# A change to a kernel

A Trainium2 kernel in raw Bass for eight cores. Each change is traced through the code before it is run; then its result is given, and at the end why.

## The inputs

From the reference program:

~~~python
D_MODEL = 2048
BATCH = 16
SEQ = 256
DEPTH = 1
DEC_BATCH = 8
DEC_SEQ = 1024
PAST_LEN = 512
GRID_W = 64
N_HEADS = 16
N_KV_HEADS = 4
HEAD_DIM = 128
ROPE_THETA = 10000.0
Q_BLOCK = 128
N_RET_HEADS = 8
RET_KEY_DIM = 128
RET_VAL_DIM = 256
RET_CHUNK = 128
D_FF = ((8 * D_MODEL // 3 + 255) // 256) * 256
EPS = 1e-6
ATTN_Q = N_HEADS * HEAD_DIM
ATTN_KV = N_KV_HEADS * HEAD_DIM
RET_QK = N_RET_HEADS * RET_KEY_DIM
RET_V = N_RET_HEADS * RET_VAL_DIM
IN_SPLITS = (ATTN_Q, ATTN_KV, ATTN_KV, RET_QK, RET_QK, RET_V, RET_V, D_MODEL, D_MODEL)
IN_OFFSETS = tuple(sum(IN_SPLITS[:i + 1]) for i in range(len(IN_SPLITS) - 1))
N_IN = sum(IN_SPLITS)
kernel_name = 'hybrid_gqa_retention_prefix_dit_step'
def setup_inputs(seed: int = 0) -> dict:
    key = jax.random.key(seed)
    ks = jax.random.split(key, 32)
    f32 = jnp.float32
    def nrm(k, shape, scale):
        return jax.random.normal(k, shape, f32) * scale
    base_decay = jnp.log(2.0 ** (5.0 + jnp.arange(N_RET_HEADS, dtype=f32)) - 1.0)
    return {
        'x_prompt': nrm(ks[0], (BATCH, SEQ, D_MODEL), 1.0),
        'x_sample': nrm(ks[1], (DEC_BATCH, DEC_SEQ, D_MODEL), 1.0),
        'cache_attn_k': nrm(ks[2], (DEC_BATCH, DEPTH, PAST_LEN, N_KV_HEADS, HEAD_DIM), 1.0),
        'cache_attn_v': nrm(ks[3], (DEC_BATCH, DEPTH, PAST_LEN, N_KV_HEADS, HEAD_DIM), 1.0),
        'state_ret_fwd': nrm(ks[4], (DEC_BATCH, DEPTH, N_RET_HEADS, RET_KEY_DIM, RET_VAL_DIM), 0.5),
        'state_ret_bwd': nrm(ks[5], (DEC_BATCH, DEPTH, N_RET_HEADS, RET_KEY_DIM, RET_VAL_DIM), 0.5),
        'c': nrm(ks[6], (DEC_BATCH, D_MODEL), 1.0),
        'c_ctx': nrm(ks[7], (D_MODEL,), 1.0),
        'norm_attn': 1.0 + nrm(ks[8], (DEPTH, D_MODEL), 0.01),
        'norm_ffn': 1.0 + nrm(ks[9], (DEPTH, D_MODEL), 0.01),
        'w_mod': nrm(ks[10], (DEPTH, D_MODEL, 6 * D_MODEL), 0.5 * D_MODEL ** -0.5),
        'b_mod': nrm(ks[11], (DEPTH, 6 * D_MODEL), 0.01),
        'w_in': nrm(ks[12], (DEPTH, D_MODEL, N_IN), D_MODEL ** -0.5),
        'q_norm': 1.0 + nrm(ks[13], (DEPTH, HEAD_DIM), 0.01),
        'k_norm': 1.0 + nrm(ks[14], (DEPTH, HEAD_DIM), 0.01),
        'ret_decay_fwd': base_decay[None, :] + nrm(ks[15], (DEPTH, N_RET_HEADS), 0.01),
        'ret_decay_bwd': base_decay[None, :] + nrm(ks[16], (DEPTH, N_RET_HEADS), 0.01),
        'ret_norm': 1.0 + nrm(ks[17], (DEPTH, RET_V), 0.01),
        'w_branch_attn': nrm(ks[18], (DEPTH, ATTN_Q, D_MODEL), ATTN_Q ** -0.5),
        'w_branch_ret': nrm(ks[19], (DEPTH, RET_V, D_MODEL), RET_V ** -0.5),
        'w_out': nrm(ks[20], (DEPTH, D_MODEL, D_MODEL), D_MODEL ** -0.5),
        'w_ffn_gate': nrm(ks[21], (DEPTH, D_MODEL, D_FF), D_MODEL ** -0.5),
        'w_ffn_up': nrm(ks[22], (DEPTH, D_MODEL, D_FF), D_MODEL ** -0.5),
        'w_ffn_down': nrm(ks[23], (DEPTH, D_FF, D_MODEL), D_FF ** -0.5),
        'final_norm': 1.0 + nrm(ks[24], (D_MODEL,), 0.01),
    }
~~~

## The kernel

This version passes the check below. Parts that the changes do not touch are left out, as marked.

~~~python
import math
import bisect
from contextlib import ExitStack
import numpy as np
import concourse.bass as bass
import concourse.mybir as mybir
# ... lines 7 to 12 stand in the diff
DFF = 5632
NIN = 13312
EPS = 1e-6
NTOK = 1536
NSLOT = 4
STOP = 99
SLOTE = 4096
# ... lines 20 to 26 stand in the diff
    t += [(0, 16, 5120 + 256 * i, 256) for i in range(32)]
    return t
def w_in_index(c0):
# ... lines 30 to 33 left out
    return 28 + (c0 - 5120) // 256
TILES = {
    "w_mod": [(0, 16, 256 * i, 256) for i in range(48)],
# ... lines 37 to 46 stand in the diff
    for (_, nk, _, nc_) in TILES[name]:
        offs.append(o)
        o += 128 * nk * nc_
    return offs, o
def pack_weight(name, W):
    W = np.asarray(W, dtype=np.float32)
    offs, total = tile_offsets(name)
    out = np.empty((total,), np.float32)
    for (r0, nk, c0, nc_), o in zip(TILES[name], offs):
        blk = W[r0:r0 + nk * 128, c0:c0 + nc_].reshape(nk, 128, nc_).transpose(1, 0, 2)
        out[o:o + 128 * nk * nc_] = blk.reshape(-1)
    return out
class Buf:
    __slots__ = ("name", "last_w", "readers", "excl", "by_eng")
    def __init__(self, name="", excl=False):
        self.name = name
        self.last_w = None
        self.readers = []
        self.excl = excl
        self.by_eng = {}
# ... lines 67 to 74 left out
        self.last = None
class Op:
    __slots__ = ("eng", "fn", "deps", "signal", "cnt", "dsem", "dval", "is_dma", "epoch", "idx", "cdep")
    def __init__(self, eng, fn, epoch, idx):
# ... lines 79 to 84 left out
        self.dsem = None
# ... lines 86 to 98 left out
class Kern:
    ENGS = ("pe", "act", "dve", "pool", "sp")
    def __init__(self, nc, stack):
# ... lines 102 to 104 left out
        self.sem = {e: stack.enter_context(nc.semaphore("s_" + e)) for e in self.ENGS}
# ... lines 106 to 118 left out
    def dsem(self, name, group=False, exempt=False):
        d = DSem(self.stack.enter_context(self.nc.semaphore("d_" + name)), name, group, exempt)
        self.dsems.append(d)
        return d
    def _adddep(self, op, d):
# ... lines 124 to 131 left out
        if d.is_dma:
            if op.is_dma and d.dsem is op.dsem and d.dsem.group:
# ... lines 134 to 177 left out
    def dma(self, queue, fn, dsem, reads=(), writes=(), is_out=False, bar=False):
# ... lines 179 to 181 left out
        o.dsem = dsem
        dsem.n += 1
        o.dval = 16 * dsem.n
        dsem.last = o
# ... lines 186 to 190 left out
    def flush(self):
# ... lines 192 to 198 left out
        for e in self.ENGS:
            h = self.h[e]
            known = self.known[e]
            for o in self.pending[e]:
                need = {}
                for d in o.deps:
                    if d.is_dma:
                        key, val = d.dsem.h, (16 * d.dsem.n if d.dsem.group else d.dval)
# ... lines 207 to 216 left out
                if o.is_dma:
                    ins.then_inc(o.dsem.h, 16)
# ... lines 219 to 221 left out
    def barrier(self):
        fin = {}
        for e in ("pe", "act", "dve", "pool"):
            o = self.lastop[e]
            if o is not None and not o.is_dma and o.epoch == self.epoch:
                o.signal = True
                fin[e] = o
        self.finals[self.epoch] = fin
        deps = list(fin.values())
        for d in self.dsems:
            if not d.exempt and d.last is not None:
                deps.append(d.last)
        self.flush()
        self.epoch += 1
        self.bar_deps = deps
        self.bar_pending = {"pe", "act", "dve", "sp"}
    def finish(self):
# ... lines 239 to 241 left out
        for o in self.out_dmas:
            if fin.get(o.dsem.h, 0) < o.dval:
                fin[o.dsem.h] = o.dval
        for key, val in fin.items():
            h.wait_ge(key, val)
def build():
    nc = bass.Bass("TRN2", target_bir_lowering=False)
    def din(name, shape):
        return nc.dram_tensor(name, list(shape), F32, kind="ExternalInput").ap()
    def dout(name, shape):
        return nc.dram_tensor(name, list(shape), F32, kind="ExternalOutput").ap()
    x_d = din("x", [NTOK, D])
# ... lines 254 to 258 left out
    ctab_d = din("ctab", [128, NCT])
# ... lines 260 to 264 left out
    def wt(nm, idx):
        (_, nk, _, nc_) = TILES[nm][idx]
        o = woffs[nm][idx]
# ... lines 268 to 273 stand in the diff
    nsf_d = dout("nsf", [2, 8, 128, 256])
    nsb_d = dout("nsb", [2, 8, 128, 256])
    with ExitStack() as st0:
        K = Kern(nc, st0)
        uniq = [0]
        def sbt(st, name, shape, dt):
            uniq[0] += 1
            return st.enter_context(nc.sbuf_tensor(f"sb_{name}_{uniq[0]}", list(shape), dt))
        def MM(out, lhsT, rhs, start, stop, reads, writes):
            K.op("pe", lambda: nc.tensor.matmul(out, lhsT=lhsT, rhs=rhs, start=start, stop=stop), reads, writes)
        def TRP(out, in_, ident, reads, writes):
            K.op("pe", lambda: nc.tensor.transpose(out, in_, ident), reads, writes)
        def ACT(out, in_, func, reads, writes, scale=1.0, bias=0.0, accum_out=None):
            if accum_out is None:
                K.op("act", lambda: nc.scalar.activation(out=out, in_=in_, func=func, bias=bias, scale=scale), reads, writes)
            else:
                K.op("act", lambda: nc.scalar.activation(out=out, in_=in_, func=func, bias=bias, scale=scale, accum_out=accum_out), reads, writes)
        def TS(out, in0, s1, s2, op0, op1, reads, writes):
            if s2 is None:
                K.op("dve", lambda: nc.vector.tensor_scalar(out=out, in0=in0, scalar1=s1, scalar2=None, op0=op0), reads, writes)
            else:
                K.op("dve", lambda: nc.vector.tensor_scalar(out=out, in0=in0, scalar1=s1, scalar2=s2, op0=op0, op1=op1), reads, writes)
        def TT(out, in0, in1, op, reads, writes):
            K.op("dve", lambda: nc.vector.tensor_tensor(out=out, in0=in0, in1=in1, op=op), reads, writes)
        def STT(out, in0, scalar, in1, op0, op1, reads, writes):
            K.op("dve", lambda: nc.vector.scalar_tensor_tensor(out=out, in0=in0, scalar=scalar, in1=in1, op0=op0, op1=op1), reads, writes)
        def CPV(out, in_, reads, writes):
            K.op("dve", lambda: nc.vector.tensor_copy(out=out, in_=in_), reads, writes)
        def CPA(out, in_, reads, writes):
            K.op("act", lambda: nc.scalar.copy(out=out, in_=in_), reads, writes)
# ... lines 304 to 310 stand in the diff
        sct = sbt(st0, "sct", [128, 16, 2], BF16)
# ... lines 312 to 324 stand in the diff
        cb = Buf("const")
        csem = K.dsem("const", group=True)
# ... lines 327 to 338 stand in the diff
                i = rot["mm"] % 4
            elif group == "mm2":
                i = (0, 1, 5)[rot["mm2"] % 3]
            elif group == "bo":
                i = 2 + rot["bo"] % 2
            elif group == "aux":
                i = 4 + rot["aux"] % 2
            else:
                i = 6 + rot["tr"] % 2
            rot[group] += 1
            return pbk[i], pbb[i]
        def wload(parts):
            s = rot["w"] % NSLOT
            rot["w"] += 1
            for src, off in parts:
                ne = src.shape[1]
                DMA("pool", wsl[s][:, off:off + ne], src, wsem[s], [], [wbuf[s]])
            return wsl[s], wbuf[s]
        def wview(slot, off, nk, ncol):
            return slot[:, off:off + nk * ncol].rearrange("p (k n) -> p k n", k=nk)
# ... lines 359 to 365 stand in the diff
        if STOP <= -5:
            K.finish()
# ... lines 368 to 383 left out
        mb2 = Buf("mod2")
        modq = list(range(48 if STOP >= 0 else 0))
        def mod_step(n=1, bk_=None):
            for _ in range(n):
# ... lines 388 to 390 left out
                slot, wb = wload([(wt("w_mod", cblk), 0)])
                wv = wview(slot, 0, 16, 256)
# ... lines 393 to 402 left out
        def mod_flush():
            mod_step(len(modq))
            if not gsf_done[0]:
# ... lines 406 to 411 stand in the diff
                return
            k_ = min(n, 16 - (48 - len(modq)))
# ... lines 414 to 419 left out
        def col(t3, j, w):
            return t3[:, j, w:w + 1]
# ... lines 422 to 430 left out
        for seg in SEGS:
            if STOP < 1 or (STOP < 5 and seg["name"] == "P"):
                continue
            tok0, ntok, w, latent = seg["tok0"], seg["ntok"], seg["w"], seg["latent"]
# ... lines 435 to 441 stand in the diff
                with ExitStack() as st1:
                    xsl = [sbt(st1, f"xsl{i}", [128, D], F32) for i in range(2)]
                    xn = [sbt(st1, f"xn{i}", [128, D], BF16) for i in range(2)]
# ... lines 445 to 450 left out
                    def p1_A(t):
                        s = t % 2
                        DMA("sp", xsl[s][:], x_d[tok0 + t * 128: tok0 + (t + 1) * 128, :], xsem[s], [], [xb[s]])
# ... lines 454 to 485 left out
                K.barrier()
# ... lines 487 to 494 left out
                def acc_fm(bk, bkb, ncols, lhs_fn, rhs_fn, nk, reads_fn):
                    for k in range(nk):
                        MM(bk[:, 0:ncols], lhs_fn(k), rhs_fn(k), k == 0, k == nk - 1, reads_fn(k), [bkb])
                with ExitStack() as st2:
                  if STOP >= 2:
# ... lines 500 to 506 left out
                      t1_ = [sbt(st2, f"t1{i}", [128, 512], F32) for i in range(2)]
                      t2_ = [sbt(st2, f"t2{i}", [128, 512], F32) for i in range(2)]
                      nrm_i = [0]
# ... lines 510 to 515 stand in the diff
                          vout = sbt(st2, "vout", [128, 4, 512], F32)
                      kTb = [[Buf() for _ in range(12)] for _ in range(4)]
                      vb = [[Buf() for _ in range(2)] for _ in range(12)]
# ... lines 519 to 521 left out
                      rdb = [Buf(), Buf()]
                      pTb = [Buf() for _ in range(3)]
                      cksem = cvsem
                      def qk_norm_A(bk, bkb, normcol):
# ... lines 526 to 528 left out
                          sqt, rst, knt = sqt_[pi], rst_[pi], knt_[pi]
                          sqb, rsb, knb = sqb_[pi], rsb_[pi], knb_[pi]
# ... lines 531 to 536 left out
                      def qk_norm_B(pi, dst, dstbufs, tokc0, is_k_out=None):
                          n = 512
                          knt, t1, t2 = knt_[pi], t1_[pi], t2_[pi]
                          knb, t1b, t2b = knb_[pi], t1b_[pi], t2b_[pi]
# ... lines 541 to 548 stand in the diff
                              if is_k_out is not None:
                                  g = is_k_out
                                  tb_, tbb = bank("tr")
# ... lines 552 to 597 left out
                      if not latent:
                          DMA("sp", nk_d.rearrange("(t p) c -> p t c", p=128), kout[:], osem, [koutb], [], is_out=True)
# ... lines 600 to 611 left out
                      if not latent:
                          DMA("sp", nv_d.rearrange("(t p) c -> p t c", p=128), vout[:], osem, [voutb], [], is_out=True)
                      if latent:
                          DMA("pool", vall[:, 8:12, :], cv_d.rearrange("(c p) n -> p c n", p=128), cksem, [],
                              [vb[8 + c][jj] for c in range(4) for jj in range(2)], bar=True)
                          for c in range(4):
                              DMA("sp", cks[:], ck_d[c * 128:(c + 1) * 128, :], xsem[0], [], [ckb])
# ... lines 619 to 645 left out
                      def q_attn(g, j):
                          if True:
# ... lines 648 to 661 left out
                              for idx in range(len(steps)):
                                  hl, q0, qn, i, kc, nkc, un = steps[idx]
                                  if idx + 2 < len(steps):
                                      emit_st(idx + 2)
                                  ob, obb = obanks[un % 2]
# ... lines 667 to 671 left out
                                  MM(db[:, 0:qn], onesb[:], p_[:, 0:qn], i == 0, i == nkc - 1, [cb, pTb[idx % 3]], [dbb])
                                  if i == nkc - 1:
                                      head = 4 * g + hl
# ... lines 675 to 682 stand in the diff
                      q_proj_chain(*qtiles[0])
                      for qi_, (g, j) in enumerate(qtiles):
# ... lines 685 to 687 left out
                K.barrier()
                with ExitStack() as st3:
                  if STOP >= 3:
                      def two(name, shape, dt):
                          return [sbt(st3, f"{name}{i}", shape, dt) for i in range(2)]
# ... lines 693 to 705 left out
                      Sfb = sbt(st3, "Sfb", [128, 8, 256], BF16)
                      Sbb = sbt(st3, "Sbb", [128, 8, 256], BF16)
# ... lines 708 to 713 stand in the diff
                          if n is None:
                              return [Buf(), Buf()]
                          return [[Buf() for _ in range(n)] for _ in range(2)]
# ... lines 717 to 719 left out
                      sgb = [[[Buf() for _ in range(2)] for _ in range(2)] for _ in range(2)]
# ... lines 721 to 793 left out
                      def chain_gen(h):
                          pp = h % 2
                          for si, (c0, ncs) in enumerate(seg["seqs"]):
                              Sf, Sfx = S32[2 * si], S32b[2 * si]
                              Sb_, Sbx = S32[2 * si + 1], S32b[2 * si + 1]
                              if latent:
                                  DMA("sp", Sf[:], sf_d[h, :, :], ssem[2 * si], [], [Sfx])
                                  DMA("sp", Sb_[:], sb_d[h, :, :], ssem[2 * si + 1], [], [Sbx])
# ... lines 802 to 819 left out
                              if not latent:
                                  DMA("sp", nsf_d[si, h, :, :], Sf[:], ssem[2 * si], [Sfx], [], is_out=True)
                                  DMA("sp", nsb_d[si, h, :, :], Sb_[:], ssem[2 * si + 1], [Sbx], [], is_out=True)
# ... lines 823 to 851 left out
                          def tailB_fn(cp):
                              tb_, tbb = bank("tr")
                              tpv = tb_[:].bitcast(BF16)
                              for e2 in range(2):
                                  for e in range(2):
                                      TRP(tpv[:, (2 * e2 + e) * 128:(2 * e2 + e + 1) * 128], ont[e2][:, e * 128:(e + 1) * 128], identb[:],
                                          [onb[e2], cb], [tbb])
# ... lines 859 to 867 stand in the diff
                              nxt_ = head_fn(cp + 1) if cp + 1 < ncp else None
                              tailA_fn(cur, cp)
                              yield
# ... lines 871 to 876 stand in the diff
                      for h in range(8):
                          nxt = proj_gen(h + 1) if h + 1 < 8 else None
                          for _ in chain_gen(h):
# ... lines 880 to 882 left out
                          if nxt is not None:
# ... lines 884 to 1047 stand in the diff
def _const_table():
    ct = np.zeros((128, NCT), np.float32)
# ... lines 1050 to 1081 left out
def kernel(x_prompt, x_sample, cache_attn_k, cache_attn_v, state_ret_fwd, state_ret_bwd, c, c_ctx,
# ... lines 1083 to 1085 left out
    x_prompt, x_sample = f(x_prompt), f(x_sample)
    ctab = _const_table()
# ... lines 1088 to 1094 stand in the diff
        "w_u": pack_weight("w_u", w_ffn_up[0]), "w_d": pack_weight("w_d", w_ffn_down[0]),
    }
# ... lines 1097 to 1139 left out
~~~

## The check

Each version is built for the chip and then run in the instruction-level simulator with its race detector on. The run must end, and the outputs must be finite and agree with the reference within bounds. A version can fail by a data race, a semaphore race, a deadlock, NaN or inf, wrong values, a read of memory that it has not written, or a refusal by the build. The simulator fills memory that was never written with NaN and refuses most reads of bytes that still belong to an earlier tile.

## Change 1, to the kernel above

~~~diff
--- before.py
+++ after.py
@@ -7,6 +7,7 @@
 from concourse.bass_utils import run_bass_kernel_spmd
 F32 = mybir.dt.float32
 BF16 = mybir.dt.bfloat16
+I32 = mybir.dt.int32
 AF = mybir.ActivationFunctionType
 ALU = mybir.AluOpType
 D = 2048
@@ -20,7 +21,6 @@
 PC_BMOD, PC_NA, PC_NF, PC_FN, PC_RN, PC_C, PC_CC, PC_QN, PC_KN, PC_DF, PC_DB, NPC = 0, 96, 112, 128, 144, 160, 176, 192, 193, 194, 202, 210
 CT_ID, CT_RM, CT_DF, CT_MF, CT_DB, CT_MB, CT_I2, CT_XF, CT_XB, CT_ZF, CT_ZB, CT_COS, CT_SIN, NCT = (
     0, 128, 256, 384, 512, 640, 768, 896, 1024, 1152, 1153, 1154, 2178, 3202)
-FFN_GROUPS = [(0, 5), (5, 5), (10, 4), (14, 4), (18, 4)]
 def _w_in_tiles():
     t = [(0, 16, 256 * i, 256) for i in range(12)]
     t += [(0, 16, 3072 + 128 * i, 128) for i in range(16)]
@@ -37,10 +37,10 @@
     "w_in": _w_in_tiles(),
     "w_ba": [(0, 16, 256 * i, 256) for i in range(8)],
     "w_br": [(0, 16, 256 * i, 256) for i in range(8)],
-    "w_out": [(0, 16, 256 * i, 256) for i in range(8)],
+    "w_out": [(1024 * kc, 8, 512 * n, 512) for n in range(4) for kc in range(2)],
     "w_g": [(0, 16, 256 * i, 256) for i in range(22)],
     "w_u": [(0, 16, 256 * i, 256) for i in range(22)],
-    "w_d": [(256 * tl0, 2 * ntl, 256 * cgo, 256) for (tl0, ntl) in FFN_GROUPS for cgo in range(8)],
+    "w_d": [(1024 * kc, 8 if kc < 5 else 4, 512 * n, 512) for n in range(4) for kc in range(6)],
 }
 def tile_offsets(name):
     offs, o = [], 0
@@ -268,6 +268,10 @@
         return wflat[nm][o:o + 128 * nk * nc_].rearrange("(p e) -> p e", p=128)
     def win_t(c0):
         return wt("w_in", w_in_index(c0))
+    fnr_d = din("fnr", [D])
+    oas_d = nc.dram_tensor("oas", [16, 128, NTOK], BF16, kind="Internal").ap()
+    ors_d = nc.dram_tensor("ors", [16, 128, NTOK], BF16, kind="Internal").ap()
+    grow_d = nc.dram_tensor("grow", [4, D], F32, kind="Internal").ap()
     y_d = dout("y", [NTOK, D])
     nk_d = dout("nk", [512, 512])
     nv_d = dout("nv", [512, 512])
@@ -304,7 +308,7 @@
         def DMA(queue, out, in_, dsem, reads, writes, is_out=False, bar=False):
             eng = nc.sync if queue == "sp" else nc.gpsimd
             K.dma(queue, lambda: eng.dma_start(out=out, in_=in_), dsem, reads, writes, is_out=is_out, bar=bar)
-        ctab = sbt(st0, "ctab", [128, NCT], F32)
+        ctab = sbt(st0, "ctab", [128, CT_COS], F32)
         pcol = sbt(st0, "pcol", [128, NPC], F32)
         identb = sbt(st0, "identb", [128, 128], BF16)
         onesb = sbt(st0, "onesb", [128, 128], BF16)
@@ -312,13 +316,13 @@
         modt = sbt(st0, "modt", [128, 96, 2], F32)
         gsa = sbt(st0, "gsa", [128, 16, 2], F32)
         gsf = sbt(st0, "gsf", [128, 16, 2], F32)
+        gT = sbt(st0, "gT", [64, 128], F32)
+        gstage = sbt(st0, "gstage", [128, 4, 16], F32)
         lg = sbt(st0, "lg", [128, 16], F32)
         gch = sbt(st0, "gch", [128, 16], F32)
         zt = sbt(st0, "zt", [128, 16], F32)
         tmp16 = sbt(st0, "tmp16", [128, 16], F32)
         wsl = [sbt(st0, f"wsl{i}", [128, SLOTE], BF16) for i in range(NSLOT)]
-        oaT = sbt(st0, "oaT", [128, 16, 1024], BF16)
-        orT = sbt(st0, "orT", [128, 16, 1024], BF16)
         pbk = [st0.enter_context(nc.psum_tensor(f"pbk{i}", [128, 512], F32)) for i in range(8)]
         pbb = [Buf(f"pbk{i}", excl=True) for i in range(8)]
         ident = ctab[:, CT_ID:CT_ID + 128]
@@ -327,12 +331,21 @@
         mb = Buf("mod")
         wbuf = [Buf(f"w{i}") for i in range(NSLOT)]
         wsem = [K.dsem(f"w{i}", exempt=True) for i in range(NSLOT)]
-        oab = [[Buf() for _ in range(2)] for _ in range(16)]
-        orb = [[Buf() for _ in range(8)] for _ in range(16)]
+        oasb = [[Buf() for _ in range(3)] for _ in range(16)]
+        orsb = [[Buf() for _ in range(3)] for _ in range(16)]
+        growb = Buf()
+        oaS = [sbt(st0, f"oaS{i}", [128, 512], BF16) for i in range(2)]
+        oaSb = [Buf(), Buf()]
+        spsem = [K.dsem(f"sp{i}") for i in range(4)]
+        ldsem = [K.dsem("ldo"), K.dsem("ldr")]
+        grsem = K.dsem("grow")
+        bcsem = [K.dsem("bc0"), K.dsem("bc1")]
         osem = K.dsem("out")
         xsem = [K.dsem("x0"), K.dsem("x1")]
+        x4sem = [K.dsem(f"x4{i}") for i in range(4)]
         ssem = [K.dsem(f"st{i}") for i in range(4)]
         cvsem = K.dsem("cv")
+        csnsem = K.dsem("csn")
         rot = {"mm": 0, "aux": 0, "tr": 0, "w": 0, "mm2": 0, "bo": 0}
         def bank(group):
             if group == "mm":
@@ -359,7 +372,7 @@
         def rstd_from(dst, src, n, reads, writes):
             ACT(dst, src, AF.Ln, reads, writes, scale=1.0 / n, bias=EPS)
             ACT(dst, dst, AF.Exp, writes, writes, scale=-0.5)
-        DMA("sp", ctab[:], ctab_d[:, :], csem, [], [cb])
+        DMA("sp", ctab[:], ctab_d[:, 0:CT_COS], csem, [], [cb])
         DMA("sp", pcol[:], pcols_d[:, :], csem, [], [cb])
         K.op("dve", lambda: nc.vector.memset(onesb[:], 1.0), [], [cb])
         CPA(identb[:], ident, [cb], [cb])
@@ -406,6 +419,14 @@
                 gsf_done[0] = True
                 for w in range(2):
                     STT(gsf[:, :, w], modt[:, 64:80, w], 1.0, pcol[:, PC_NF:PC_NF + 16], ALU.add, ALU.mult, [mb2, cb], [mb2])
+                for w in range(2):
+                    for gi, c0 in ((0, 32), (1, 80)):
+                        gsrc = gstage[:, 2 * w + gi, :]
+                        TS(gsrc, modt[:, c0:c0 + 16, w], 0.5 if gi == 0 else 1.0, None, ALU.mult, None, [mb2], [mb2])
+                tb_, tbb = bank("tr")
+                TRP(tb_[0:64, 0:128], gstage[:].rearrange("p g k -> p (g k)"), ident, [mb2, cb], [tbb])
+                CPV(gT[:], tb_[0:64, 0:128], [tbb], [mb2])
+                DMA("sp", grow_d.rearrange("g (k p) -> (g k) p", p=128), gT[:], grsem, [mb2], [growb])
         gsa_done = [False]
         def mod_first(n):
             if gsa_done[0]:
@@ -435,7 +456,7 @@
             ntile = ntok // 128
             nblk = ntok // 512
             with ExitStack() as stS:
-                hT = sbt(stS, "hT", [128, 16, 1024], BF16)
+                hT = sbt(stS, "hT", [128, 16, ntok], BF16)
                 hTb = [[Buf() for _ in range(16)] for _ in range(8)]
                 def hreads(k, nb):
                     return [hTb[4 * nb + i][k] for i in range(4)]
@@ -510,6 +531,9 @@
                       pT = [sbt(st2, f"pT{i}", [128, 512], BF16) for i in range(3)]
                       rdt = [sbt(st2, f"rdt{i}", [128, 512], F32) for i in range(2)]
                       if latent:
+                          csn = sbt(st2, "csn", [128, 2, 1024], F32)
+                          csb = Buf()
+                          DMA("sp", csn[:], ctab_d[:, CT_COS:CT_COS + 2048].rearrange("p (a t) -> p a t", a=2), csnsem, [], [csb], bar=True)
                           cks = sbt(st2, "cks", [128, 512], F32)
                       else:
                           kout = sbt(st2, "kout", [128, 4, 512], F32)
@@ -541,8 +565,8 @@
                           if latent:
                               ab2, abb2 = bank("aux")
                               MM(ab2[:, 0:n], ctab[:, CT_RM:CT_RM + 128], knt[:], True, True, [knb, cb], [abb2])
-                              TT(t1[:], knt[:], ctab[:, CT_COS + tokc0:CT_COS + tokc0 + n], ALU.mult, [knb, cb], [t1b])
-                              TT(t2[:], ab2[:, 0:n], ctab[:, CT_SIN + tokc0:CT_SIN + tokc0 + n], ALU.mult, [abb2, cb], [t2b])
+                              TT(t1[:], knt[:], csn[:, 0, tokc0:tokc0 + n], ALU.mult, [knb, csb], [t1b])
+                              TT(t2[:], ab2[:, 0:n], csn[:, 1, tokc0:tokc0 + n], ALU.mult, [abb2, csb], [t2b])
                               TT(dst, t1[:], t2[:], ALU.add, [t1b, t2b], dstbufs)
                           else:
                               CPA(dst, knt[:], [knb], dstbufs)
@@ -675,8 +699,10 @@
                                       rd_ = rdt[un % 2]
                                       K.op("dve", lambda db=db, qn=qn, rd_=rd_: nc.vector.reciprocal(out=rd_[:, 0:qn], in_=db[:, 0:qn]),
                                            [dbb], [rdb[un % 2]])
-                                      TT(oaT[:, head, q0:q0 + qn], ob[:, 0:qn], rd_[:, 0:qn], ALU.mult, [obb, rdb[un % 2]],
-                                         [oab[head][q0 // 512]])
+                                      os_, osb = oaS[un % 2], oaSb[un % 2]
+                                      TT(os_[:, 0:qn], ob[:, 0:qn], rd_[:, 0:qn], ALU.mult, [obb, rdb[un % 2]], [osb])
+                                      DMA("sp", oas_d[head, :, tok0 + q0:tok0 + q0 + qn], os_[:, 0:qn], spsem[un % 2], [osb],
+                                          [oasb[head][(tok0 + q0) // 512]])
                               if latent:
                                   mod_step(1)
                       qtiles = [(g, j) for g in range(4) for j in range(2)]
@@ -708,6 +734,8 @@
                       S32 = [sbt(st3, f"S32_{i}", [128, 256], F32) for i in range(4)]
                       sc = [sbt(st3, f"sc{i}", [128, 512], BF16) for i in range(2)]
                       ont = [sbt(st3, f"ont{i}", [128, 256], BF16) for i in range(2)]
+                      orS = two("orS", [128, 2, 1024], BF16)
+                      orSb = [Buf(), Buf()]
                       st6 = sbt(st3, "st6", [128, 2, 6], F32)
                       mv = sbt(st3, "mv", [128, 2, 4], F32)
                       def twob(n=None):
@@ -859,9 +887,9 @@
                               for e2 in range(2):
                                   c = cp * 2 + e2
                                   for e in range(2):
-                                      STT(orT[:, 2 * h + e, c * 128:(c + 1) * 128], tpv[:, (2 * e2 + e) * 128:(2 * e2 + e + 1) * 128],
+                                      STT(orS[pp][:, e, c * 128:(c + 1) * 128], tpv[:, (2 * e2 + e) * 128:(2 * e2 + e + 1) * 128],
                                           pcol[:, PC_RN + 2 * h + e:PC_RN + 2 * h + e + 1], sgT[pp][:, e, c * 128:(c + 1) * 128],
-                                          ALU.mult, ALU.mult, [tbb, cb, sgb[pp][e][c // 4]], [orb[2 * h + e][c]])
+                                          ALU.mult, ALU.mult, [tbb, cb, sgb[pp][e][c // 4]], [orSb[pp]])
                           ncp = nchunk // 2
                           cur = head_fn(0)
                           for cp in range(ncp):
@@ -871,6 +899,9 @@
                               tailB_fn(cp)
                               yield
                               cur = nxt_
+                          for e in range(2):
+                              DMA("sp", ors_d[2 * h + e, :, tok0:tok0 + ntok], orS[pp][:, e, 0:ntok], spsem[2 + pp], [orSb[pp]],
+                                  [orsb[2 * h + e][(tok0 + i * 512) // 512] for i in range(nblk)])
                       g0 = proj_gen(0)
                       for _ in g0:
                           pass
@@ -884,164 +915,153 @@
                               for _ in nxt:
                                   pass
                 K.barrier()
-            with ExitStack() as st4:
-              if STOP >= 4:
-                  xT = sbt(st4, "xT", [128, 16, 512], F32)
-                  hB = sbt(st4, "hB", [128, 16, 512], BF16)
-                  mT = sbt(st4, "mT", [128, 16, 512], BF16)
-                  iot = [sbt(st4, f"iot{i}", [128, D], F32) for i in range(2)]
-                  tA = sbt(st4, "tA", [128, 2, 512], F32)
-                  sgu = [sbt(st4, f"sgu{i}", [128, 2, 512], BF16) for i in range(2)]
-                  sga, sgr = sgu[0], sgu[1]
-                  rs4 = sbt(st4, "rs4", [128, 512], F32)
-                  tmpf2 = [sbt(st4, f"tmpf{i}", [128, 512], F32) for i in range(2)]
-                  tB = tmpf2[0]
-                  sq4 = [sbt(st4, f"sq4_{i}", [128, 512], BF16) for i in range(2)]
-                  xTb = [Buf() for _ in range(16)]
-                  hBb = [Buf() for _ in range(16)]
-                  mTb = [Buf() for _ in range(16)]
-                  iob = [Buf(), Buf()]
-                  rsb4 = Buf()
-                  tmpb2 = [Buf(), Buf()]
-                  tBb = tmpb2[0]
-                  tAb = [Buf(), Buf()]
-                  sgub = [Buf(), Buf()]
-                  sgab, sgrb = sgub[0], sgub[1]
-                  sq4b = [Buf(), Buf()]
-                  sqi = [0]
-                  ioi = [0]
-                  def sumsq_sq(j):
-                      s = sqi[0] % 2
-                      sqi[0] += 1
-                      ACT(sq4[s][:], xT[:, j, :], AF.Square, [xTb[j]], [sq4b[s]])
-                      return s
-                  def sumsq_mm(s, first, last, ssbk, ssbb):
-                      MM(ssbk[:], onesb[:], sq4[s][:], first, last, [sq4b[s], cb], [ssbb])
-                  def sumsq_chunk(j, first, last, ssbk, ssbb):
-                      sumsq_mm(sumsq_sq(j), first, last, ssbk, ssbb)
-                  mod_flush()
-                  for tb in range(nblk):
-                      t0 = tok0 + tb * 512
-                      l0 = tb * 512
-                      for t in range(4):
-                          s = ioi[0] % 2
-                          ioi[0] += 1
-                          DMA("sp", iot[s][:], x_d[t0 + t * 128: t0 + (t + 1) * 128, :], xsem[s], [], [iob[s]])
-                          for k4 in range(4):
-                              tb_, tbb = bank("tr")
-                              for kk in range(4):
-                                  k = k4 * 4 + kk
-                                  TRP(tb_[:, kk * 128:(kk + 1) * 128], iot[s][:, k * 128:(k + 1) * 128], ident, [iob[s], cb], [tbb])
-                              dst = xT[:, k4 * 4:(k4 + 1) * 4, t * 128:(t + 1) * 128]
-                              src = tb_[:].rearrange("p (k t) -> p k t", k=4)
-                              if k4 % 2 == 0:
-                                  CPA(dst, src, [tbb], [xTb[k4 * 4 + i] for i in range(4)])
-                              else:
-                                  CPV(dst, src, [tbb], [xTb[k4 * 4 + i] for i in range(4)])
-                      ssbk, ssbb = pbk[5], pbb[5]
-                      for j in range(16):
-                          sumsq_chunk(j, j == 0, j == 15, ssbk, ssbb)
-                      rstd_from(rs4[:], ssbk[:], D, [ssbb], [rsb4])
-                      for j in range(16):
-                          STT(tmpf2[j % 2][:], xT[:, j, :], col(gsa, j, w), rs4[:], ALU.mult, ALU.mult, [xTb[j], mb, rsb4], [tmpb2[j % 2]])
-                          ACT(hB[:, j, :], tmpf2[j % 2][:], AF.Identity, [tmpb2[j % 2], mb], [hBb[j]], bias=col(modt, j, w))
-                      for cg in range(8):
-                          slot, wb = wload([(win_t(9216 + 256 * cg), 0)])
+                with ExitStack() as st4:
+                      reg = sbt(st4, "reg", [128, 44, 512], BF16)
+                      mT = sbt(st4, "mT", [128, 16, 512], BF16)
+                      x1 = sbt(st4, "x1", [128, 4, D], F32)
+                      bc = [sbt(st4, f"bc{i}", [128, D], F32) for i in range(2)]
+                      xnn = [sbt(st4, f"xnn{i}", [128, D], BF16) for i in range(2)]
+                      sga = sbt(st4, "sga", [128, 2, 512], F32)
+                      sgr = sbt(st4, "sgr", [128, 2, 512], F32)
+                      sgu = sga[:].rearrange("p a b -> p (a b)").bitcast(BF16).rearrange("p (a b c) -> p a b c", a=2, b=2)
+                      tA = sbt(st4, "tA", [128, 2, 512], F32)
+                      tB = [sbt(st4, f"tB{i}", [128, 512], F32) for i in range(2)]
+                      st = sbt(st4, "st", [128, 4, 8], F32)
+                      sti = sbt(st4, "sti", [128, 4, 2], I32)
+                      regb = [Buf() for _ in range(44)]
+                      mTb = [Buf() for _ in range(16)]
+                      x1b = [[Buf() for _ in range(4)] for _ in range(4)]
+                      bcb = [Buf(), Buf()]
+                      xnb4 = [Buf(), Buf()]
+                      sgab, sgrb, tAb, tBb = ([Buf(), Buf()] for _ in range(4))
+                      stb4 = [Buf() for _ in range(4)]
+                      rotB = [0]
+                      def tmpf():
+                          i = rotB[0] % 2
+                          rotB[0] += 1
+                          return tB[i], tBb[i]
+                      def rsqrt(t):
+                          b = [stb4[t]]
+                          x_, h_, y_, u_ = (st[:, t, i:i + 1] for i in (4, 5, 6, 7))
+                          TT(st[:, t, 4:6], st[:, t, 0:2], st[:, t, 2:4], ALU.add, b, b)
+                          TT(x_, st[:, t, 4:5], st[:, t, 5:6], ALU.add, b, b)
+                          TS(x_, x_, 1.0 / D, EPS, ALU.mult, ALU.add, b, b)
+                          TS(h_, x_, -0.5, None, ALU.mult, None, b, b)
+                          TS(sti[:, t, 0:1], x_.bitcast(I32), 1, None, ALU.arith_shift_right, None, b, b)
+                          TS(y_.bitcast(I32), sti[:, t, 0:1], -1.0, 1597463007.0, ALU.mult, ALU.add, b, b)
+                          for _ in range(3):
+                              TT(u_, y_, y_, ALU.mult, b, b)
+                              TS(u_, u_, h_, 1.5, ALU.mult, ALU.add, b, b)
+                              TT(y_, y_, u_, ALU.mult, b, b)
+                          return y_
+                      def sumsq(t, n):
+                          ACT(xnn[t % 2][:, n * 512:(n + 1) * 512], x1[:, t, n * 512:(n + 1) * 512], AF.Square, [x1b[t][n]],
+                              [stb4[t], xnb4[t % 2]], accum_out=st[:, t, n:n + 1])
+                      def gate(cg, e, ho, dst, dstb, slot, wb, tb):
                           wv = wview(slot, 0, 16, 256)
-                          for e in range(2):
-                              bk, bkb = bank("mm")
-                              acc_fm(bk, bkb, 512, lambda k: wv[:, k, e * 128:(e + 1) * 128], lambda k: hB[:, k, :], 16, lambda k: [wb, hBb[k]])
-                              ACT(sga[:, e, :], bk[:], AF.Sigmoid, [bkb], [sgab])
-                          slot, wb = wload([(win_t(11264 + 256 * cg), 0)])
-                          wv = wview(slot, 0, 16, 256)
-                          for e in range(2):
-                              bk, bkb = bank("mm")
-                              acc_fm(bk, bkb, 512, lambda k: wv[:, k, e * 128:(e + 1) * 128], lambda k: hB[:, k, :], 16, lambda k: [wb, hBb[k]])
-                              ACT(sgr[:, e, :], bk[:], AF.Sigmoid, [bkb], [sgrb])
-                          slot, wb = wload([(wt("w_ba", cg), 0)])
-                          wv = wview(slot, 0, 16, 256)
-                          for e in range(2):
-                              bk, bkb = bank("mm")
-                              acc_fm(bk, bkb, 512, lambda k: wv[:, k, e * 128:(e + 1) * 128], lambda k: oaT[:, k, l0:l0 + 512], 16,
-                                     lambda k: [wb, oab[k][tb]])
-                              TT(tA[:, e, :], bk[:], sga[:, e, :], ALU.mult, [bkb, sgab], [tAb[e]])
-                          slot, wb = wload([(wt("w_br", cg), 0)])
-                          wv = wview(slot, 0, 16, 256)
-                          for e in range(2):
-                              bk, bkb = bank("mm")
-                              acc_fm(bk, bkb, 512, lambda k: wv[:, k, e * 128:(e + 1) * 128], lambda k: orT[:, k, l0:l0 + 512], 16,
-                                     lambda k: [wb] + [orb[k][4 * tb + i] for i in range(4)])
-                              TT(tB[:], bk[:], sgr[:, e, :], ALU.mult, [bkb, sgrb], [tBb])
-                              TT(mT[:, 2 * cg + e, :], tA[:, e, :], tB[:], ALU.add, [tAb[e], tBb], [mTb[2 * cg + e]])
-                      pend = None
-                      for cg in range(8):
-                          slot, wb = wload([(wt("w_out", cg), 0)])
-                          wv = wview(slot, 0, 16, 256)
-                          for e in range(2):
-                              j = 2 * cg + e
-                              bk, bkb = bank("mm")
-                              acc_fm(bk, bkb, 512, lambda k: wv[:, k, e * 128:(e + 1) * 128], lambda k: mT[:, k, :], 16, lambda k: [wb, mTb[k]])
-                              if pend is not None:
-                                  sumsq_mm(pend[0], pend[1] == 0, False, ssbk, ssbb)
-                              STT(xT[:, j, :], bk[:], col(modt, 32 + j, w), xT[:, j, :], ALU.mult, ALU.add, [bkb, mb2, xTb[j]], [xTb[j]])
-                              pend = (sumsq_sq(j), j)
-                      sumsq_mm(pend[0], False, True, ssbk, ssbb)
-                      rstd_from(rs4[:], ssbk[:], D, [ssbb], [rsb4])
-                      for j in range(16):
-                          STT(tmpf2[j % 2][:], xT[:, j, :], col(gsf, j, w), rs4[:], ALU.mult, ALU.mult, [xTb[j], mb2, rsb4], [tmpb2[j % 2]])
-                          ACT(hB[:, j, :], tmpf2[j % 2][:], AF.Identity, [tmpb2[j % 2], mb2], [hBb[j]], bias=col(modt, 48 + j, w))
-                      for gi, (tl0, ntl) in enumerate(FFN_GROUPS):
-                          nch = 2 * ntl
-                          for ti in range(ntl):
-                              c0 = 256 * (tl0 + ti)
-                              slot, wb = wload([(wt("w_g", tl0 + ti), 0)])
+                          bk, bkb = bank("mm")
+                          acc_fm(bk, bkb, 512, lambda k: wv[:, k, e * 128:(e + 1) * 128], lambda k: hT[:, k, tb * 512:(tb + 1) * 512], 16,
+                                 lambda k: [wb] + hreads(k, tb))
+                          ACT(dst[:, e, :], bk[:], AF.Tanh, [bkb], [dstb[e]], scale=0.5)
+                      mod_flush()
+                      fnb_src = fnr_d.partition_broadcast(128)
+                      for tb in range(nblk):
+                          t0 = tok0 + tb * 512
+                          blk = t0 // 512
+                          for t in range(4):
+                              DMA("sp", x1[:, t, :], x_d[t0 + t * 128: t0 + (t + 1) * 128, :], x4sem[t], [], x1b[t])
+                          DMA("sp", reg[:, 0:16, :], oas_d[:, :, t0:t0 + 512].rearrange("k p t -> p k t"), ldsem[0],
+                              [oasb[k][blk] for k in range(16)], regb[0:16])
+                          DMA("sp", reg[:, 16:32, :], ors_d[:, :, t0:t0 + 512].rearrange("k p t -> p k t"), ldsem[1],
+                              [orsb[k][blk] for k in range(16)], regb[16:32])
+                          DMA("sp", bc[0][:], grow_d[2 * w, :].partition_broadcast(128), bcsem[0], [growb], [bcb[0]])
+                          DMA("sp", bc[1][:], grow_d[2 * w + 1, :].partition_broadcast(128), bcsem[1], [growb], [bcb[1]])
+                          for cg in range(8):
+                              slot, wb = wload([(win_t(9216 + 256 * cg), 0)])
+                              for e in range(2):
+                                  gate(cg, e, 0, sga, sgab, slot, wb, tb)
+                              slot, wb = wload([(win_t(11264 + 256 * cg), 0)])
+                              for e in range(2):
+                                  gate(cg, e, 1, sgr, sgrb, slot, wb, tb)
+                              for src, r0 in (("w_ba", 0), ("w_br", 16)):
+                                  slot, wb = wload([(wt(src, cg), 0)])
+                                  wv = wview(slot, 0, 16, 256)
+                                  for e in range(2):
+                                      bk, bkb = bank("mm")
+                                      acc_fm(bk, bkb, 512, lambda k: wv[:, k, e * 128:(e + 1) * 128], lambda k: reg[:, r0 + k, :], 16,
+                                             lambda k: [wb, regb[r0 + k]])
+                                      if r0 == 0:
+                                          STT(tA[:, e, :], sga[:, e, :], 1.0, bk[:], ALU.add, ALU.mult, [bkb, sgab[e]], [tAb[e]])
+                                      else:
+                                          tb2, tb2b = tmpf()
+                                          STT(tb2[:], sgr[:, e, :], 1.0, bk[:], ALU.add, ALU.mult, [bkb, sgrb[e]], [tb2b])
+                                          TT(mT[:, 2 * cg + e, :], tA[:, e, :], tb2[:], ALU.add, [tAb[e], tb2b], [mTb[2 * cg + e]])
+                          for n in range(4):
+                              ns = slice(n * 512, (n + 1) * 512)
+                              ws = [wload([(wt("w_out", 2 * n + kc), 0)]) for kc in range(2)]
+                              wvs = [wview(s_, 0, 8, 512) for s_, _ in ws]
+                              for t in range(4):
+                                  bk, bkb = bank("mm")
+                                  acc_fm(bk, bkb, 512, lambda k: mT[:, k, t * 128:(t + 1) * 128], lambda k: wvs[k // 8][:, k % 8, :], 16,
+                                         lambda k: [ws[k // 8][1], mTb[k]])
+                                  tb2, tb2b = tmpf()
+                                  TT(tb2[:], bk[:], bc[0][:, ns], ALU.mult, [bkb, bcb[0]], [tb2b])
+                                  TT(x1[:, t, ns], x1[:, t, ns], tb2[:], ALU.add, [x1b[t][n], tb2b], [x1b[t][n]])
+                                  sumsq(t, n)
+                          DMA("sp", bc[0][:], fnb_src, bcsem[0], [], [bcb[0]])
+                          for t in range(4):
+                              y_ = rsqrt(t)
+                              TS(xnn[t % 2][:], x1[:, t, :], y_, None, ALU.mult, None, x1b[t] + [stb4[t]], [xnb4[t % 2]])
+                              for k8 in range(2):
+                                  tb_, tbb = bank("tr")
+                                  tpv = tb_[:].bitcast(BF16)
+                                  for kk in range(8):
+                                      k = k8 * 8 + kk
+                                      TRP(tpv[:, kk * 128:(kk + 1) * 128], xnn[t % 2][:, k * 128:(k + 1) * 128], identb[:], [xnb4[t % 2], cb], [tbb])
+                                  for kk in range(8):
+                                      k = k8 * 8 + kk
+                                      dst = mT[:, k, t * 128:(t + 1) * 128]
+                                      src = tpv[:, kk * 128:(kk + 1) * 128]
+                                      if k8 == 0:
+                                          ACT(dst, src, AF.Identity, [tbb, mb2], [mTb[k]], scale=col(gsf, k, w), bias=col(modt, 48 + k, w))
+                                      else:
+                                          TS(dst, src, col(gsf, k, w), col(modt, 48 + k, w), ALU.mult, ALU.add, [tbb, mb2], [mTb[k]])
+                          for ti in range(22):
+                              slot, wb = wload([(wt("w_g", ti), 0)])
                               wv = wview(slot, 0, 16, 256)
-                              su = sgu[ti % 2]
+                              su = sgu[:, ti % 2]
                               for e in range(2):
                                   bk, bkb = bank("mm")
-                                  acc_fm(bk, bkb, 512, lambda k: wv[:, k, e * 128:(e + 1) * 128], lambda k: hB[:, k, :], 16, lambda k: [wb, hBb[k]])
-                                  ACT(su[:, e, :], bk[:], AF.Silu, [bkb], [sgub[ti % 2]])
-                              slot, wb = wload([(wt("w_u", tl0 + ti), 0)])
+                                  acc_fm(bk, bkb, 512, lambda k: wv[:, k, e * 128:(e + 1) * 128], lambda k: mT[:, k, :], 16, lambda k: [wb, mTb[k]])
+                                  ACT(su[:, e, :], bk[:], AF.Silu, [bkb], [sgab[ti % 2]])
+                              slot, wb = wload([(wt("w_u", ti), 0)])
                               wv = wview(slot, 0, 16, 256)
                               for e in range(2):
                                   ci = 2 * ti + e
                                   bk, bkb = bank("mm")
-                                  acc_fm(bk, bkb, 512, lambda k: wv[:, k, e * 128:(e + 1) * 128], lambda k: hB[:, k, :], 16, lambda k: [wb, hBb[k]])
-                                  TT(mT[:, ci, :], bk[:], su[:, e, :], ALU.mult, [bkb, sgub[ti % 2]], [mTb[ci]])
-                          r0 = 256 * tl0
-                          lastg = gi == len(FFN_GROUPS) - 1
-                          pend = None
-                          for cgo in range(8):
-                              slot, wb = wload([(wt("w_d", 8 * gi + cgo), 0)])
-                              wv = wview(slot, 0, nch, 256)
-                              for e in range(2):
-                                  j = 2 * cgo + e
-                                  bk, bkb = bank("mm")
-                                  acc_fm(bk, bkb, 512, lambda k: wv[:, k, e * 128:(e + 1) * 128], lambda k: mT[:, k, :], nch, lambda k: [wb, mTb[k]])
-                                  if pend is not None:
-                                      sumsq_mm(pend[0], pend[1] == 0, False, ssbk, ssbb)
-                                  STT(xT[:, j, :], bk[:], col(modt, 80 + j, w), xT[:, j, :], ALU.mult, ALU.add, [bkb, mb2, xTb[j]], [xTb[j]])
-                                  if lastg:
-                                      pend = (sumsq_sq(j), j)
-                          if lastg:
-                              sumsq_mm(pend[0], False, True, ssbk, ssbb)
-                      rstd_from(rs4[:], ssbk[:], D, [ssbb], [rsb4])
-                      for j in range(16):
-                          STT(xT[:, j, :], xT[:, j, :], pcol[:, PC_FN + j:PC_FN + j + 1], rs4[:], ALU.mult, ALU.mult, [xTb[j], cb, rsb4], [xTb[j]])
-                      for t in range(4):
-                          s = ioi[0] % 2
-                          ioi[0] += 1
-                          for j4 in range(4):
-                              tb_, tbb = bank("tr")
-                              for jj in range(4):
-                                  j = j4 * 4 + jj
-                                  TRP(tb_[:, jj * 128:(jj + 1) * 128], xT[:, j, t * 128:(t + 1) * 128], ident, [xTb[j], cb], [tbb])
-                              if j4 % 2 == 0:
-                                  CPA(iot[s][:, j4 * 512:(j4 + 1) * 512], tb_[:], [tbb], [iob[s]])
-                              else:
-                                  CPV(iot[s][:, j4 * 512:(j4 + 1) * 512], tb_[:], [tbb], [iob[s]])
-                          DMA("sp", y_d[t0 + t * 128: t0 + (t + 1) * 128, :], iot[s][:], xsem[s], [iob[s]], [], is_out=True)
-            K.barrier()
+                                  acc_fm(bk, bkb, 512, lambda k: wv[:, k, e * 128:(e + 1) * 128], lambda k: mT[:, k, :], 16, lambda k: [wb, mTb[k]])
+                                  TT(reg[:, ci, :], bk[:], su[:, e, :], ALU.mult, [bkb, sgab[ti % 2]], [regb[ci]])
+                          for n in range(4):
+                              ns = slice(n * 512, (n + 1) * 512)
+                              bks = [(pbk[4 * (n % 2) + t], pbb[4 * (n % 2) + t]) for t in range(4)]
+                              for kc in range(6):
+                                  nk = 8 if kc < 5 else 4
+                                  slot, wb = wload([(wt("w_d", 6 * n + kc), 0)])
+                                  wv = wview(slot, 0, nk, 512)
+                                  for t in range(4):
+                                      for kk in range(nk):
+                                          k = 8 * kc + kk
+                                          MM(bks[t][0][:], reg[:, k, t * 128:(t + 1) * 128], wv[:, kk, :], k == 0, k == 43, [wb, regb[k]], [bks[t][1]])
+                              for t in range(4):
+                                  tb2, tb2b = tmpf()
+                                  TT(tb2[:], bks[t][0][:], bc[1][:, ns], ALU.mult, [bks[t][1], bcb[1]], [tb2b])
+                                  TT(x1[:, t, ns], x1[:, t, ns], tb2[:], ALU.add, [x1b[t][n], tb2b], [x1b[t][n]])
+                                  sumsq(t, n)
+                          for t in range(4):
+                              y_ = rsqrt(t)
+                              STT(x1[:, t, :], x1[:, t, :], y_, bc[0][:], ALU.mult, ALU.mult, x1b[t] + [stb4[t], bcb[0]], x1b[t])
+                              DMA("sp", y_d[t0 + t * 128: t0 + (t + 1) * 128, :], x1[:, t, :], x4sem[t], x1b[t], [], is_out=True)
+                      K.barrier()
         K.finish()
         print(f"[kernel] ops={K.nops} waits={K.nwait}", flush=True)
     return nc
@@ -1088,7 +1108,7 @@
     def cols(v):
         return np.asarray(v, np.float32).reshape(-1, 128).T
     shared = {
-        "ctab": ctab,
+        "ctab": ctab, "fnr": f(final_norm),
         "w_mod": pack_weight("w_mod", w_mod[0]), "w_in": pack_weight("w_in", w_in[0]),
         "w_ba": pack_weight("w_ba", w_branch_attn[0]), "w_br": pack_weight("w_br", w_branch_ret[0]),
         "w_out": pack_weight("w_out", w_out[0]), "w_g": pack_weight("w_g", w_ffn_gate[0]),
~~~

### Trace

**Step 1. Hunks in order.**
- `I32` is added and `FFN_GROUPS` removed. `w_out` and `w_d` become 512-column tiles of 8 (or 4) row chunks.
- New DRAM: input `fnr`, Internal `oas`, `ors`, `grow`.
- `ctab` in SBUF shrinks to `CT_COS` columns. `gT`, `gstage` and `oaS` appear; `oaT` and `orT` go.
- New Bufs `oasb`, `orsb`, `growb`, and semaphores `spsem`, `ldsem`, `grsem`, `bcsem`, `x4sem`, `csnsem`.
- `mod_flush` builds gate rows and stores them to `grow_d`.
- `hT` takes `ntok` columns. `csn` holds cos/sin in st2.
- Attention output spills through `oaS`, retention output through `orS`.
- st4 moves inside stS and is rewritten token-major: `reg`, `mT`, `x1`, `bc`, `xnn`, tanh gates, integer-seeded rsqrt, banks 0-7 for the down projection.
- The host passes `fnr`.

**Step 2. Weight tiles.** `w_out` lists n outer, kc inner: index `2 * n + kc`, as read. `w_d` gives index `6 * n + kc`; kc=5 starts at row 5120 with 4 chunks and ends at 5632 = DFF. A tile is 8*512 = 4096 elements = `SLOTE`. k runs 0..43 through `8 * kc + kk`; the last is 40+3 = 43, where `k == 43` stops the group. These agree.

**Step 3. Space.** st0 per partition: ctab 1154*4 = 4616, pcol 840, identb and onesb 512, sct 64, modt 768, gsa and gsf 256, gT 512, gstage 256, four 16-column tiles 256, wsl 32768, oaS 2048: 42896. hT at ntok 1024 is 32768. st4: reg 45056, mT 16384, x1 32768, bc 16384, xnn 8192, sga, sgr, tA and tB 16384, st 128, sti 32: 135328. The sum is 210992. The Trainium skill's SBUF page leaves about 208 KiB. The margin is about 1,800 bytes, so padding and unseen tiles matter. The passing version's st4 peak: st0 there is 42896 + 8192 - 768 - 2048 + 65536 = 113808, its st4 98304, total 212112. The new peak is 1120 bytes lower, and st0 tiles in unprinted lines count in both. Only an unseen stS-level tile (lines 487 to 494 are left out) could upset this. st2 and st3 lose 64 KiB of st0 and gain at most 8 KiB each.

**Step 4. Cos/sin.** `ctab_d[:, CT_COS:CT_COS + 2048]` is columns 1154..3202; a=0 is cos, a=1 starts at 2178 = `CT_SIN`. The load writes `csb`, and both TTs read `csb`. `K.barrier()` precedes st2, and sp is in `bar_pending`. Closed.

**Step 5. Attention spill.** Could the TT overwrite `oaS[un % 2]` while its DMA still reads? The DMA lists `osb` as read and the next TT lists it as write, so the TT waits for the store. Then at most one DMA is in flight on each `spsem[0..1]`, and no wait can be met by another DMA's increments. Coverage: qtiles are 4 groups by 2, and the written head and q0 are those that `oaT` took. For 256-token sequences two units land in one `oasb` block; that is an extra wait only.

**Step 6. Retention spill.** Two DMAs (e = 0, 1) go out on one semaphore `spsem[2 + pp]` together, and the skill's DMA page warns that an intermediate value can be filled by the later one. Does anything wait for the first alone? Writers of `orS[pp]` at h+2 wait for both readers; the flush collects `need` per semaphore, its combining line being left out, but the second value is the full count. The `ldsem[1]` load comes after `K.barrier()`, whose `d.last` is the later DMA. Each `orsb[2h+e]` has its own row, so DMA two does not wait on DMA one. The waits on the total hold. The DMAs sit after the generator's last yield, and `for _ in chain_gen(h)` runs it out.

**Step 7. Gate rows.** `gstage[:, 2w+gi, :]` takes modt 32..47 (times 0.5) and 80..95. The transpose of [128, 64] gives row 16g+k, column p; the `grow` view `(g k) p` puts it at feature 128k+p. Attention gate is row 2w, FFN row 2w+1, as `bc[0]` and `bc[1]` load. The load reads `growb`, written by the `grsem` DMA. The DMA's source gT is covered by `mb2`.

**Step 8. Gates.** sigmoid(v) = 0.5(1 + tanh(v/2)); `scale=0.5`, then `(sga + 1.0) * bk`. The sum is doubled and the 0.5 in the row undoes it. Each STT has one PSUM input, as the PSUM page requires. hT replaces the recomputed hB; its scope stS now encloses st4, and `hreads(k, tb)` names 4 tiles. The st1 lines writing hT are mostly left out; it is the projections' input. `sgu[:, 0]` covers 2048 bytes, exactly `sga[:, 0, :]`, so `sgab[ti % 2]` guards the alias.

**Step 9. rsqrt.** Are operands legal? The shift reads and writes int32 with immediate 1; the vector page says bit mode takes an immediate as a raw pattern, so an int 1 must be encoded as such, and the builder's encoding is not shown. Next, `-1.0 * i + 1597463007.0` goes through fp32, rounding by at most about 64 of some 1.6e9, negligible for a seed. Seed error near 3.4% falls to about 2e-3, 5e-6 and below fp32 rounding in three trips. `h_ = -0.5x`, `u = y*y*h + 1.5`: correct sign. All operands are fp32 or int32 in SBUF, and every step lists `stb4[t]`.

**Step 10. Block flow.** For n=0, t=0: mm bank, TT with `bc[0]`, add to x1, Square with accum into st column 0. After n=3 the four columns are summed. `bc[0]` is reloaded with `fnr` after its readers (`bcb[0]`). xnn junk from Square is ordered by `xnb4`. bf16 transposes fill 8*128 columns = 2 KiB, one bank, as whole aligned words. mT is overwritten after w_out's matmuls by `mTb[k]`. reg 0..43 is rewritten under `regb`.

**Step 11. Down projection banks.** n=0 uses 0-3, n=1 uses 4-7: four open groups in four separate banks, so no `first_mm` clears another's bits. The `pbb` Bufs are shared with `bank`, so overlap with tr banks 6, 7 is ordered.

**Step 12. Reload and end.** y's DMA reads `x1b[t]`; the next block's load on the same `x4sem[t]` writes it, and that semaphore is not a group, so it waits. The closing `K.barrier()` sits inside st4 and waits for every non-exempt `d.last` before memory is reused. Internal DRAM is read only where spilled: 16 rows over tok0..tok0+ntok.

**Step 13. Weighing.** No certain fault was found. What remains is the encoding of the shift immediate and unseen stS tiles against a margin of about 1,800 bytes. The riskiest new access is the reload of `ors_d`, closed by the barrier's `deps.append(d.last)` with `orsb` named on both sides. The forecast is that the version will pass.

Verdict before the run: it passes the check (chance of passing: 80 in 100).

### Result

The version passed the check. It also gave the right result on a Trainium2 chip.

## Why change 1 passed

A near version failed with a semaphore race:

~~~text
SemaphoreRace: SP (I-22297) waits for semaphore $120 d_x0 >= 176, which can be met by SP (I-22290) (incremented it to 176) and also by SP (I-22294) (incremented it to 192): on hardware the wait may pass after either.
~~~

From that version to this one:

~~~diff
--- before.py
+++ after.py
@@ -343,4 +343,5 @@
         osem = K.dsem("out")
         xsem = [K.dsem("x0"), K.dsem("x1")]
+        x4sem = [K.dsem(f"x4{i}") for i in range(4)]
         ssem = [K.dsem(f"st{i}") for i in range(4)]
         cvsem = K.dsem("cv")
@@ -969,5 +970,5 @@
                           blk = t0 // 512
                           for t in range(4):
-                              DMA("sp", x1[:, t, :], x_d[t0 + t * 128: t0 + (t + 1) * 128, :], xsem[t % 2], [], x1b[t])
+                              DMA("sp", x1[:, t, :], x_d[t0 + t * 128: t0 + (t + 1) * 128, :], x4sem[t], [], x1b[t])
                           DMA("sp", reg[:, 0:16, :], oas_d[:, :, t0:t0 + 512].rearrange("k p t -> p k t"), ldsem[0],
                               [oasb[k][blk] for k in range(16)], regb[0:16])
@@ -1060,5 +1061,5 @@
                               y_ = rsqrt(t)
                               STT(x1[:, t, :], x1[:, t, :], y_, bc[0][:], ALU.mult, ALU.mult, x1b[t] + [stb4[t], bcb[0]], x1b[t])
-                              DMA("sp", y_d[t0 + t * 128: t0 + (t + 1) * 128, :], x1[:, t, :], xsem[t % 2], x1b[t], [], is_out=True)
+                              DMA("sp", y_d[t0 + t * 128: t0 + (t + 1) * 128, :], x1[:, t, :], x4sem[t], x1b[t], [], is_out=True)
                       K.barrier()
         K.finish()
~~~

The easiest place to break is the four-tile traffic on `x1`. The loop issues four loads in a row, and the final loop issues four stores of `x1[:, t, :]`, none waiting for the one before. `x4sem = [K.dsem(f"x4{i}") for i in range(4)]` gives each t its own count, and on one t the next load waits for the last store through `x1b[t]`.

The near version used `xsem[t % 2]`, so t=0 and t=2 shared `d_x0`. Counting its DMAs, if the latent segment runs first (`SEGS` is not printed): 4 from `p1_A` over 8 tiles, 4 from `cks`, then loads t=0 and t=2 reach 144 and 160, and stores reach 176 and 192. That matches the message. Likely I-22290 and I-22294 are the stores of t=0 and t=2, and I-22297 is the wait before the next block's load of t=0.

The rule comes from the message and the skill's DMA page: a DMA's 16 increments land independently, so with two in flight on one semaphore an intermediate value proves neither. The loads of t=0 and t=2 also shared `d_x0` in the near version; the message does not name them.

The trace in hindsight. The forecast was right. Step 12 decided it, with "on the same `x4sem[t]`" and the wait that follows; it did not set out what sharing one semaphore between two t would do, though steps 5 and 6 asked that about other semaphores. The final step ranked `ors_d` riskiest, not this place.

One claim of step 9 is false: "rounding by at most about 64". The fp32 constant alone is 33 off (1597463040); with 16 for the shifted integer and 32 for the result, the bound near x = 1 is about 81, still harmless to the seed.

The space sums recount correctly: 42896, 135328 and 210992. Steps 3, 6, 8 and 9 leaned on left-out lines or unseen encoding; the pass settles space and the shift immediate, and the chip run the values.

To carry over. When a change issues several DMAs without a wait between them, check that any two in flight together on one semaphore are never told apart by an intermediate count; a semaphore each, as here, a wait between them or a wait on the total serves.
